# Ordering the sliding-window layer's rotated-query buffer after the residual-stream stores to DRAM

A Trainium2 kernel in raw Bass, reviewed for correctness before it was run.

## The reference

~~~python
import jax, jax.numpy as jnp
from jax import lax
import numpy as np
D_MODEL = 2048
BATCH = 1
SEQ = 512
DEPTH = 2
N_MIXERS = 2
BLOCK = 128
NEG_INF = -1e30
RMS_EPS = 1e-6
FOX_HEAD_DIM = 64
FOX_HEADS = D_MODEL // FOX_HEAD_DIM
FOX_WIDTH = FOX_HEADS * FOX_HEAD_DIM
FOX_IN = 4 * FOX_WIDTH + FOX_HEADS
SWA_HEAD_DIM = 64
SWA_Q_HEADS = D_MODEL // SWA_HEAD_DIM
SWA_KV_HEADS = SWA_Q_HEADS // 8
SWA_GROUP = SWA_Q_HEADS // SWA_KV_HEADS
SWA_WINDOW = 128
SWA_WIDTH = SWA_Q_HEADS * SWA_HEAD_DIM
SWA_KV_WIDTH = SWA_KV_HEADS * SWA_HEAD_DIM
SWA_IN = 2 * SWA_WIDTH + 2 * SWA_KV_WIDTH
ROPE_THETA = 500000.0
ROT_DIM = SWA_HEAD_DIM // 4
N_FOX_LAYERS = (DEPTH + 1) // 2
N_SWA_LAYERS = DEPTH // 2
def rmsnorm(x, g):
    x32 = x.astype(jnp.float32)
    y = x32 * lax.rsqrt(jnp.mean(x32 * x32, axis=-1, keepdims=True) + RMS_EPS)
    return (y * g.astype(jnp.float32)).astype(x.dtype)
def partial_rope(x, pos):
    half = ROT_DIM // 2
    inv_freq = ROPE_THETA ** (-jnp.arange(half, dtype=jnp.float32) / half)
    ang = pos[:, None] * inv_freq[None, :]
    cos = jnp.cos(ang)[None, :, None, :]
    sin = jnp.sin(ang)[None, :, None, :]
    x32 = x.astype(jnp.float32)
    x1, x2 = x32[..., :half], x32[..., half:ROT_DIM]
    rot = jnp.concatenate([x1 * cos - x2 * sin, x2 * cos + x1 * sin], axis=-1)
    return jnp.concatenate([rot.astype(x.dtype), x[..., ROT_DIM:]], axis=-1)
def fox_attention(q, k, v, log_f):
    B, S, H, d = q.shape
    nb = S // BLOCK
    scale = d ** -0.5
    c = jnp.cumsum(log_f, axis=1).transpose(0, 2, 1)
    kf = k.astype(jnp.float32)
    key_pos = jnp.arange(S)
    qb = q.reshape(B, nb, BLOCK, H, d).transpose(1, 0, 2, 3, 4)
    cb = c.reshape(B, H, nb, BLOCK).transpose(2, 0, 1, 3)
    def one_block(args):
        qi, ci, i = args
        s = jnp.einsum('bqhd,bkhd->bhqk', qi.astype(jnp.float32), kf) * scale
        s = s + ci[..., None] - c[:, :, None, :]
        qpos = i * BLOCK + jnp.arange(BLOCK)
        mask = key_pos[None, :] <= qpos[:, None]
        s = jnp.where(mask[None, None], s, NEG_INF)
        p = jax.nn.softmax(s, axis=-1).astype(v.dtype)
        return jnp.einsum('bhqk,bkhd->bqhd', p, v)
    out = lax.map(one_block, (qb, cb, jnp.arange(nb)))
    return out.transpose(1, 0, 2, 3, 4).reshape(B, S, H * d)
def swa_attention(q, k, v, sinks):
    B, S = q.shape[:2]
    nb = S // BLOCK
    scale = SWA_HEAD_DIM ** -0.5
    qb = q.reshape(B, nb, BLOCK, SWA_KV_HEADS, SWA_GROUP, SWA_HEAD_DIM)
    def band(t):
        tp = jnp.pad(t, ((0, 0), (BLOCK, 0), (0, 0), (0, 0)))
        tp = tp.reshape(B, nb + 1, BLOCK, SWA_KV_HEADS, SWA_HEAD_DIM)
        return jnp.concatenate([tp[:, :-1], tp[:, 1:]], axis=2)
    kw, vw = band(k), band(v)
    s = jnp.einsum('bnqhgd,bnkhd->bnhgqk', qb.astype(jnp.float32), kw.astype(jnp.float32)) * scale
    t_loc = jnp.arange(BLOCK)[:, None]
    j_loc = jnp.arange(2 * BLOCK)[None, :]
    diff = t_loc + BLOCK - j_loc
    key_abs = (jnp.arange(nb)[:, None, None] - 1) * BLOCK + j_loc[None]
    mask = (diff >= 0)[None] & (diff < SWA_WINDOW)[None] & (key_abs >= 0)
    s = jnp.where(mask[None, :, None, None], s, NEG_INF)
    sink = sinks.astype(jnp.float32).reshape(SWA_KV_HEADS, SWA_GROUP)[None, None, :, :, None, None]
    m = jnp.maximum(jnp.max(s, axis=-1, keepdims=True), sink)
    e = jnp.exp(s - m)
    denom = jnp.sum(e, axis=-1, keepdims=True) + jnp.exp(sink - m)
    p = (e / denom).astype(v.dtype)
    o = jnp.einsum('bnhgqk,bnkhd->bnqhgd', p, vw)
    return o.reshape(B, S, SWA_WIDTH)
def first_inputs(seed: int = 0) -> dict:
    key = jax.random.key(seed)
    ks = jax.random.split(key, 10)
    x = jax.random.normal(ks[0], (BATCH, SEQ, D_MODEL), jnp.float32)
    norm_g = 1.0 + 0.02 * jax.random.normal(ks[1], (DEPTH, D_MODEL), jnp.float32)
    fox_w_in = jax.random.normal(ks[2], (N_FOX_LAYERS, D_MODEL, FOX_IN), jnp.float32) * D_MODEL ** -0.5
    fox_b_f = (jnp.linspace(1.0, 6.0, FOX_HEADS, dtype=jnp.float32)[None, :]
               + 0.1 * jax.random.normal(ks[3], (N_FOX_LAYERS, FOX_HEADS), jnp.float32))
    fox_w_out = jax.random.normal(ks[4], (N_FOX_LAYERS, FOX_WIDTH, D_MODEL), jnp.float32) * FOX_WIDTH ** -0.5
    swa_w_in = jax.random.normal(ks[5], (N_SWA_LAYERS, D_MODEL, SWA_IN), jnp.float32) * D_MODEL ** -0.5
    swa_sinks = 0.5 * jax.random.normal(ks[6], (N_SWA_LAYERS, SWA_Q_HEADS), jnp.float32)
    swa_w_out = jax.random.normal(ks[7], (N_SWA_LAYERS, SWA_WIDTH, D_MODEL), jnp.float32) * SWA_WIDTH ** -0.5
    final_g = 1.0 + 0.02 * jax.random.normal(ks[8], (D_MODEL,), jnp.float32)
    return {"x": x, "norm_g": norm_g, "fox_w_in": fox_w_in, "fox_b_f": fox_b_f,
            "fox_w_out": fox_w_out, "swa_w_in": swa_w_in, "swa_sinks": swa_sinks,
            "swa_w_out": swa_w_out, "final_g": final_g}
def first_block(x, norm_g, fox_w_in, fox_b_f, fox_w_out, swa_w_in, swa_sinks, swa_w_out, final_g):
    B, S, _ = x.shape
    pos = jnp.arange(S, dtype=jnp.float32)
    for i in range(DEPTH):
        h = rmsnorm(x, norm_g[i])
        j = i // N_MIXERS
        if i % N_MIXERS == 0:
            p = h @ fox_w_in[j]
            W = FOX_WIDTH
            q = p[..., :W].reshape(B, S, FOX_HEADS, FOX_HEAD_DIM)
            k = p[..., W:2 * W].reshape(B, S, FOX_HEADS, FOX_HEAD_DIM)
            v = p[..., 2 * W:3 * W].reshape(B, S, FOX_HEADS, FOX_HEAD_DIM)
            gate = p[..., 3 * W:4 * W]
            log_f = jax.nn.log_sigmoid(p[..., 4 * W:].astype(jnp.float32) + fox_b_f[j].astype(jnp.float32))
            y = fox_attention(q, k, v, log_f)
            w_out = fox_w_out[j]
        else:
            p = h @ swa_w_in[j]
            WQ, WK = SWA_WIDTH, SWA_KV_WIDTH
            q = p[..., :WQ].reshape(B, S, SWA_Q_HEADS, SWA_HEAD_DIM)
            k = p[..., WQ:WQ + WK].reshape(B, S, SWA_KV_HEADS, SWA_HEAD_DIM)
            v = p[..., WQ + WK:WQ + 2 * WK].reshape(B, S, SWA_KV_HEADS, SWA_HEAD_DIM)
            gate = p[..., WQ + 2 * WK:]
            q = partial_rope(q, pos)
            k = partial_rope(k, pos)
            y = swa_attention(q, k, v, swa_sinks[j])
            w_out = swa_w_out[j]
        y = y * jax.nn.silu(gate)
        x = x + y @ w_out
    return rmsnorm(x, final_g)
DEPTH_2 = 1
CHUNK = 64
D_RWKV = D_MODEL // 2
D_HGRN = D_MODEL - D_RWKV
RWKV_HEAD = 64
RWKV_HEADS = D_RWKV // RWKV_HEAD
DECAY_RANK = max(32, int(round(1.8 * D_RWKV ** 0.5 / 32)) * 32)
A_RANK = max(32, int(round(1.8 * D_RWKV ** 0.5 / 32)) * 32)
VRES_RANK = max(32, int(round(1.3 * D_RWKV ** 0.5 / 32)) * 32)
HGRN_EXPAND = 128
HGRN_HEADS = D_HGRN // HGRN_EXPAND
HGRN_HEAD_V = D_HGRN // HGRN_HEADS
RWKV_COLS = 4 * D_RWKV + DECAY_RANK + A_RANK
HGRN_COLS = 4 * D_HGRN
IN_COLS = RWKV_COLS + HGRN_COLS
ALPHA = (2 * DEPTH_2) ** 0.25
BETA = (8 * DEPTH_2) ** -0.25
LN_EPS = 1e-5
GN_EPS = 64e-5
RMS_EPS_2 = 1e-5
LB_FLOOR = 1e-30
def _heads(t, n):
    return t.reshape(t.shape[:-1] + (-1, n))
def _layer_norm(x, w, b):
    x = x.astype(jnp.float32)
    mu = jnp.mean(x, -1, keepdims=True)
    var = jnp.mean(jnp.square(x - mu), -1, keepdims=True)
    return (x - mu) * lax.rsqrt(var + LN_EPS) * w + b
def _token_shift(y, mu):
    y_prev = jnp.pad(y, ((0, 0), (1, 0), (0, 0)))[:, :-1]
    return y + mu * (y_prev - y)
def _rwkv7_scan(r, w, k, v, a_vec, b_vec):
    Bsz, T, H, N = r.shape
    def step(S, inp):
        r_t, w_t, k_t, v_t, a_t, b_t = inp
        sa = jnp.einsum('bhij,bhj->bhi', S, a_t)
        S = S * w_t[:, :, None, :] + sa[..., None] * b_t[:, :, None, :] + v_t[..., None] * k_t[:, :, None, :]
        return S, jnp.einsum('bhij,bhj->bhi', S, r_t)
    S0 = jnp.zeros((Bsz, H, N, N), jnp.float32)
    xs = tuple(jnp.moveaxis(t, 1, 0) for t in (r, w, k, v, a_vec, b_vec))
    _, o = lax.scan(step, S0, xs)
    return jnp.moveaxis(o, 0, 1)
def _rwkv7_branch(rw, v_first, w0, w_up, a0, a_up, k_k, k_a, r_k, gn_w, gn_b, v_mix):
    r, k, v, z, wd, ad = jnp.split(
        rw, [D_RWKV, 2 * D_RWKV, 3 * D_RWKV, 4 * D_RWKV, 4 * D_RWKV + DECAY_RANK], axis=-1)
    w_raw = w0 + jnp.tanh(wd) @ w_up
    decay = jnp.exp(-jnp.exp(-jax.nn.softplus(-w_raw) - 0.5))
    a = jax.nn.sigmoid(a0 + ad @ a_up)
    if v_mix is None:
        v_first = v
    else:
        v0, v_down, v_up = v_mix
        v = v + (v_first - v) * jax.nn.sigmoid(v0 + (v @ v_down) @ v_up)
    kk = _heads(k * k_k, RWKV_HEAD)
    kk = kk / jnp.maximum(jnp.sqrt(jnp.sum(kk * kk, -1, keepdims=True)), 1e-12)
    k = k * (1.0 + (a - 1.0) * k_a)
    rh, kh, vh = _heads(r, RWKV_HEAD), _heads(k, RWKV_HEAD), _heads(v, RWKV_HEAD)
    ah = _heads(a, RWKV_HEAD)
    o = _rwkv7_scan(rh, _heads(decay, RWKV_HEAD), kh, vh, -kk, kk * ah)
    mu = jnp.mean(o, -1, keepdims=True)
    var = jnp.mean(jnp.square(o - mu), -1, keepdims=True)
    o = (o - mu) * lax.rsqrt(var + GN_EPS) * _heads(gn_w, RWKV_HEAD) + _heads(gn_b, RWKV_HEAD)
    o = o + jnp.sum(rh * kh * _heads(r_k, RWKV_HEAD), -1, keepdims=True) * vh
    return o.reshape(rw.shape[:-1] + (D_RWKV,)) * jax.nn.silu(z), v_first
def _hgrn2_chunkwise(q, log_f, k, i):
    Bsz, T, H, DK = q.shape
    DV = i.shape[-1]
    NC = T // CHUNK
    def to_chunks(t):
        return jnp.moveaxis(t.reshape(Bsz, NC, CHUNK, H, t.shape[-1]), 1, 0)
    causal = jnp.tril(jnp.ones((CHUNK, CHUNK), bool))[None, :, :, None, None]
    def step(S, inp):
        q_c, lf_c, k_c, i_c = inp
        b = jnp.cumsum(lf_c, axis=1)
        diff = b[:, :, None] - b[:, None, :]
        decay = jnp.where(causal, jnp.exp(jnp.where(causal, diff, 0.0)), 0.0)
        att = jnp.einsum('btshd,bshd->btsh', q_c[:, :, None] * decay, k_c)
        o_intra = jnp.einsum('btsh,bshv->bthv', att, i_c)
        o_inter = jnp.einsum('bthd,bhdv->bthv', q_c * jnp.exp(b), S)
        b_last = b[:, -1]
        k_dec = k_c * jnp.exp(b_last[:, None] - b)
        S = S * jnp.exp(b_last)[..., None] + jnp.einsum('bshd,bshv->bhdv', k_dec, i_c)
        return S, o_intra + o_inter
    S0 = jnp.zeros((Bsz, H, DK, DV), jnp.float32)
    _, o = lax.scan(step, S0, (to_chunks(q), to_chunks(log_f), to_chunks(k), to_chunks(i)))
    return jnp.moveaxis(o, 0, 1).reshape(Bsz, T, H, DV)
def _hgrn2_branch(hg, lb, g_norm_w):
    q, f_raw, i_in, z = jnp.split(hg, 4, axis=-1)
    q = jax.nn.silu(q)
    log_lb = jnp.log(jnp.maximum(lb, LB_FLOOR))
    log_f = jnp.logaddexp(log_lb, jnp.log1p(-lb) + jax.nn.log_sigmoid(f_raw))
    k = (1.0 - lb) * jax.nn.sigmoid(-f_raw)
    o = _hgrn2_chunkwise(_heads(q, HGRN_EXPAND), _heads(log_f, HGRN_EXPAND),
                         _heads(k, HGRN_EXPAND), _heads(i_in, HGRN_HEAD_V))
    o = o * lax.rsqrt(jnp.mean(o * o, -1, keepdims=True) + RMS_EPS_2)
    return o.reshape(hg.shape[:-1] + (D_HGRN,)) * g_norm_w * jax.nn.silu(z)
def second_inputs(seed: int = 0) -> dict:
    key = jax.random.key(seed)
    ks = jax.random.split(key, 24)
    L, L1 = DEPTH_2, DEPTH_2 - 1
    def nrm(k, shape, s):
        return s * jax.random.normal(k, shape, jnp.float32)
    x = nrm(ks[0], (BATCH, SEQ, D_MODEL), 1.0)
    col_scale = jnp.concatenate([
        jnp.ones((2 * D_RWKV,), jnp.float32), jnp.full((D_RWKV,), BETA, jnp.float32),
        jnp.ones((D_RWKV + DECAY_RANK + A_RANK,), jnp.float32),
        jnp.ones((2 * D_HGRN,), jnp.float32), jnp.full((D_HGRN,), BETA, jnp.float32),
        jnp.ones((D_HGRN,), jnp.float32)])
    w_in = nrm(ks[1], (L, D_MODEL, IN_COLS), D_MODEL ** -0.5) * col_scale
    shift_mu = jax.random.uniform(ks[2], (L, RWKV_COLS), jnp.float32)
    ramp = (jnp.arange(D_RWKV, dtype=jnp.float32) / (D_RWKV - 1)) ** 0.85
    w_decay0 = -6.0 + 5.0 * ramp + nrm(ks[3], (L, D_RWKV), 0.1)
    w_decay_up = nrm(ks[4], (L, DECAY_RANK, D_RWKV), 0.3 * DECAY_RANK ** -0.5)
    a0 = nrm(ks[5], (L, D_RWKV), 0.1)
    a_up = nrm(ks[6], (L, A_RANK, D_RWKV), 0.3 * A_RANK ** -0.5)
    k_k = 0.85 + nrm(ks[7], (L, D_RWKV), 0.05)
    k_a = 1.0 + nrm(ks[8], (L, D_RWKV), 0.05)
    r_k = nrm(ks[9], (L, D_RWKV), 0.1)
    ln_x_w = 1.0 + nrm(ks[10], (L, D_RWKV), 0.05)
    ln_x_b = nrm(ks[11], (L, D_RWKV), 0.02)
    v_mix0 = 1.0 + nrm(ks[12], (L1, D_RWKV), 0.1)
    v_mix_down = nrm(ks[13], (L1, D_RWKV, VRES_RANK), D_RWKV ** -0.5)
    v_mix_up = nrm(ks[14], (L1, VRES_RANK, D_RWKV), 0.3 * VRES_RANK ** -0.5)
    lb_logits = nrm(ks[15], (L, D_HGRN), 0.5)
    g_norm_w = 1.0 + nrm(ks[16], (L, D_HGRN), 0.05)
    w_out = nrm(ks[17], (L, D_MODEL, D_MODEL), BETA * D_MODEL ** -0.5)
    ln_w = 1.0 + nrm(ks[18], (L, D_MODEL), 0.05)
    ln_b = nrm(ks[19], (L, D_MODEL), 0.02)
    return {"x": x, "w_in": w_in, "shift_mu": shift_mu, "w_decay0": w_decay0,
            "w_decay_up": w_decay_up, "a0": a0, "a_up": a_up, "k_k": k_k, "k_a": k_a,
            "r_k": r_k, "ln_x_w": ln_x_w, "ln_x_b": ln_x_b, "v_mix0": v_mix0,
            "v_mix_down": v_mix_down, "v_mix_up": v_mix_up, "lb_logits": lb_logits,
            "g_norm_w": g_norm_w, "w_out": w_out, "ln_w": ln_w, "ln_b": ln_b}
def second_block(x, w_in, shift_mu, w_decay0, w_decay_up, a0, a_up, k_k, k_a, r_k, ln_x_w, ln_x_b,
              v_mix0, v_mix_down, v_mix_up, lb_logits, g_norm_w, w_out, ln_w, ln_b):
    out_dtype = x.dtype
    lb_sm = jax.nn.softmax(lb_logits.astype(jnp.float32), axis=0)
    lower_bounds = jnp.cumsum(lb_sm, axis=0) - lb_sm[0]
    h = x.astype(jnp.float32)
    v_first = None
    for l in range(DEPTH_2):
        proj = jnp.einsum('btd,dc->btc', h, w_in[l].astype(jnp.float32))
        rw = _token_shift(proj[..., :RWKV_COLS], shift_mu[l])
        hg = proj[..., RWKV_COLS:]
        v_mix = None if l == 0 else (v_mix0[l - 1], v_mix_down[l - 1], v_mix_up[l - 1])
        o_rwkv, v_first = _rwkv7_branch(rw, v_first, w_decay0[l], w_decay_up[l], a0[l], a_up[l],
                                        k_k[l], k_a[l], r_k[l], ln_x_w[l], ln_x_b[l], v_mix)
        o_hgrn = _hgrn2_branch(hg, lower_bounds[l], g_norm_w[l])
        y = jnp.einsum('btc,cd->btd', jnp.concatenate([o_rwkv, o_hgrn], axis=-1), w_out[l])
        h = _layer_norm(ALPHA * h + y, ln_w[l], ln_b[l])
    return h.astype(out_dtype)
def setup_inputs(seed=0):
    out = dict(first_inputs(seed))
    for name, value in second_inputs(seed + 1).items():
        if name != "x":
            out[name + "_2"] = value
    return out
def reference(
    x, norm_g, fox_w_in, fox_b_f, fox_w_out, swa_w_in, swa_sinks, swa_w_out, final_g, w_in_2,
    shift_mu_2, w_decay0_2, w_decay_up_2, a0_2, a_up_2, k_k_2, k_a_2, r_k_2, ln_x_w_2, ln_x_b_2,
    v_mix0_2, v_mix_down_2, v_mix_up_2, lb_logits_2, g_norm_w_2, w_out_2, ln_w_2, ln_b_2,
):
    x = first_block(
        x, norm_g, fox_w_in, fox_b_f, fox_w_out, swa_w_in, swa_sinks, swa_w_out, final_g,
    )
    return second_block(
        x, w_in_2, shift_mu_2, w_decay0_2, w_decay_up_2, a0_2, a_up_2, k_k_2, k_a_2, r_k_2,
        ln_x_w_2, ln_x_b_2, v_mix0_2, v_mix_down_2, v_mix_up_2, lb_logits_2, g_norm_w_2,
        w_out_2, ln_w_2, ln_b_2,
    )
_drawn_inputs = setup_inputs
def setup_inputs(seed=0):
    import zlib
    import numpy as np
    out = dict(_drawn_inputs(seed))
    spreads = {}
    factors = {'norm_g': 6.604,
     'swa_sinks': 34.329,
     'final_g': 2.683,
     'w_decay_up_2': 8.0,
     'a0_2': 7.577,
     'a_up_2': 2.82,
     'k_k_2': 45.332,
     'k_a_2': 6.186,
     'ln_x_w_2': 20.57,
     'ln_x_b_2': 47.664,
     'g_norm_w_2': 15.595,
     'ln_b_2': 2.809}
    for name, (base, spread) in spreads.items():
        noise = np.random.default_rng([zlib.crc32(name.encode()), seed]).standard_normal(out[name].shape)
        drawn = base * np.exp(spread * noise) if base else spread * noise
        out[name] = __import__('jax').numpy.asarray(drawn.astype(out[name].dtype))
    for name, factor in factors.items():
        out[name] = (out[name] * factor).astype(out[name].dtype)
    return out
~~~

## The kernel before

This version failed with a data race:

~~~text
RaceCondition: Single-core race (core 0)
WRITE(mc) without proper synchronization with prior op READ(mc) that updates x1_stored to 48, but this WRITE only waited on x1_stored >= 32. The prior op is SDMA packets on SWDGE queue 0 (qPoolDynamic) engines 0,1,2,3,4,5,6,7,8,9,10,11,12,13,14,15 (#44 on engine 0).
Prior Instruction I-22033 :  PL DMACopy wait:S[bank_free3]>=19 out=[dt.float32@x1_set+1024:[[2048, 128], [262144, 4], [1, 512]]] in=[dt.float32@mc_set+17920:[[22080, 128], [512, 4], [1, 512]]] queue=qPoolDynamic mode=Copy oob_is_err=True cce_op=AluOpType.bypass single_packet=False ant_dge_precooked=False  update:S[x1_stored]+=16
Current Instruction I-14480 : ACT Activation wait:S[q_turned]>=1 out=[dt.float32@mc_set+17920:[[22080, 128], [1, 512]]] in=[dt.float32@bank4_set:[[512, 128], [1, 512]], 0, 1, 0] func=ActivationFunctionType.Copy  update:S[q_out_act]++1
~~~

Parts that the change does not touch are left out, as marked.

~~~python
from contextlib import ExitStack
import numpy as np
import concourse.bass as bass
from concourse import mybir
F32 = mybir.dt.float32
F32R = mybir.dt.float32r
BF16 = mybir.dt.bfloat16
U8 = mybir.dt.uint8
ALU = mybir.AluOpType
ACT = mybir.ActivationFunctionType
AX_X = mybir.AxisListType.X
P = 128
D = 2048
SEQ = 512
TT = SEQ // P
KT = D // P
N = 512
HD = 64
GROUPS = D // N
GH = N // HD
HEADS = D // HD
PAIRS = HEADS // 2
SLOTS = 8
RW = 1024
CH = 128
NCH = SEQ // CH
LEVELS = 7
HALF = 256
RANK = 64
ROT = 8
ALPHA = 2.0 ** 0.25
NEG = -1e30
RMS_EPS = 1e-6
LN_EPS = 1e-5
GN_EPS = 64e-5
HGRN_EPS = 1e-5
LB_FLOOR = 1e-30
LB_SCALE = 2.0 ** 90
EXP_HALF = float(np.exp(-0.5))
BLOCK_SLOTS = KT // 2
FOX0, OUT0 = 0, PAIRS
KV = OUT0 + GROUPS
SWA0 = KV + 1
OUT1 = SWA0 + 2 * GROUPS
BLOCKS = OUT1 + GROUPS
BR_SLOTS, OUT_SLOTS = 4 * 8, 4 * 4
ALL_SLOTS = 2 * BR_SLOTS + OUT_SLOTS
NR, NH, LEAD = 5, 4, 2
UNITS0 = 8 * PAIRS
WORDS = 54848
def at(i, rate, k):
    return k if i is None else i * rate + k
def build(nc, a, out):
    with ExitStack() as ctx:
        def sb(name, shape, dt=F32):
            return ctx.enter_context(nc.sbuf_tensor(name, shape, dt))
        def sem(name):
            return ctx.enter_context(nc.semaphore(name))
        def twin(name, words):
            with nc.sbuf_tensor(name, [P, words], F32) as plain:
# ... lines 61 to 70 left out
        banks = [ctx.enter_context(nc.psum_tensor(f"bank{b}", [P, N], F32)) for b in range(8)]
# ... lines 72 to 125 left out
        def first_block():
# ... lines 127 to 129 left out
            HI_AT, AREA_AT = NR * 1024, (NR + NH) * 1024
# ... lines 131 to 183 left out
            res_in = [sem("res_in0"), sem("res_in1")]
            x1_turned, x1_sq, x1_stored = sem("x1_turned"), sem("x1_squared"), sem("x1_stored")
            ss_ready, rstd_ready, diag_ready = sem("row_squares"), sem("rstd_ready"), sem("diag_ready")
            kv_ready, krope, kd_ready = sem("kv_ready"), sem("k_rotated"), sem("k_doubled")
# ... lines 188 to 190 left out
            S_BANK, T_BANK, O_BANK = (banks[4], banks[5]), banks[6], banks[7]
            NORMAL = (1, 2, 3, 4, 5, 6, 7, 8, 9, 10)
            FIRST = (0, 0, 0, 1, 3, 5, 7, 8, 9, 10)
            LAST = (1, 3, 5, 7, 9, 10)
# ... lines 195 to 197 left out
            def swa_steps(g, s):
                rate = 5 if g == GROUPS - 1 else 3
                first = (s - 2) * rate
                return range(max(first, 0), max(min(first + rate, 36), 0))
# ... lines 202 to 354 left out
                            pe.wait_ge(y_hi_ready, KT * (b == OUT1) + kt + 1)
                            pe.wait_ge(y_lo_ready, KT * (b == OUT1) + kt + 1)
                    outp = OUT0 <= b < KV or b >= OUT1
                    by_channel = b < OUT0 or SWA0 <= b < OUT1 and (b - SWA0) % 2 == 1
                    g = (b - SWA0) // 2
                    for kt in products(pe, b, by_channel, y_hi if outp else h_hi, y_lo if outp else h_lo, needs):
                        if kt % 2:
                            continue
                        s = kt // 2
                        if b <= OUT0 + 1:
                            fox_pe_side(pe, b, s)
                        if OUT0 < b <= KV and s < 2:
                            for cc in (2 * s, 2 * s + 1):
                                x1_turn_pe(pe, b - OUT0 - 1, cc)
                        if b == KV and s == 5:
                            pe.wait_ge(diag_ready, 4)
                            for t in range(TT):
                                mm = pe.matmul(banks[4][:, t * P:(t + 1) * P], ones[:], diag[:, t, :], start=True, stop=True)
                            mm.then_inc(ss_done, 1)
                        if SWA0 <= b <= OUT1:
                            if (b - SWA0) % 2 == 1 and b < OUT1:
                                if s < 2:
                                    swa_turn_pe(pe, g, s)
                                swa_pe_side(pe, g, s)
                            elif g >= 1:
                                swa_pe_side(pe, g - 1, 8 + s)
                    if b == 0:
                        pe.wait_ge(acc_ready, KT - 1)
                        pe.matmul(T_BANK[:], ones[:], acc, start=True, stop=True).then_inc(ss_done, 1)
                        pe.wait_ge(wfg_ready, 1)
                        for kt in range(KT):
                            mm = pe.matmul(O_BANK[0:HEADS, :], w_f[:, kt, :], x_chan[:, kt, :], start=(kt == 0),
                                           stop=(kt == KT - 1))
                        mm.then_inc(f_done, 1)
            def split_act(act, s):
                if s < BLOCKS * BLOCK_SLOTS:
                    act.wait_ge(w_full[s % NR], 16 * (s // NR + 1))
                    if s >= NH:
                        act.wait_ge(w_free, s - NH + 2)
                    act.activation(w_high[:, s % NH, :, :], w_raw[:, s % NR, :, :], ACT.Copy).then_inc(w_hi, 1)
            def fox_step_act(act, c, k):
                n = 8 * c + k
                if k < 8:
                    nk = (k % TT + 1) * P
                    act.wait_ge(max_ready, n + 1)
                    if n >= 2:
                        act.wait_ge(t_done, n - 1)
                    act.activation(prob[:, n % 2, 0:nk], S_BANK[n % 2][:, 0:nk], ACT.Exp, bias=nmax[:, k:k + 1],
                                   accum_out=rsum[:, k:k + 1]).then_inc(p_exp, 1)
                if k == 3:
                    act.wait_ge(v_turned, c + 1)
                    act.activation(vt.rearrange("p t n -> p (t n)"), O_BANK[:], ACT.Copy).then_inc(v_out, 1)
                if 1 <= k <= 8 and k % 2:
                    fox_turn_out(act, c, k - 1)
                if k == 9:
                    act.wait_ge(o_out, c + 1)
                    act.activation(y_hi[:, c, :], gate2[:, c % 2, :], ACT.Copy).then_inc(y_hi_ready, 1)
            def fox_turn_out(eng, c, k):
                n, b = 8 * c + k, k % TT
                eng.wait_ge(t_done, n + 1)
                to = probt[:, 0:b + 1, b * P:(b + 1) * P]
                frm = T_BANK[:, 0:(b + 1) * P].rearrange("p (k q) -> p k q", q=P)
                (eng.tensor_copy(to, frm) if eng is nc.vector else eng.activation(to, frm, ACT.Copy)).then_inc(t_out, 1)
            def swa_step_act(act, g, k):
                n, b = UNITS0 + 32 * g + k, k % TT
                if k < 32:
                    nk = keys(b)[1]
                    act.wait_ge(max_ready, n + 1)
                    if n >= 2:
                        act.wait_ge(t_done, n - 1)
                    act.activation(sprob[:, n % 2, 0:nk], S_BANK[n % 2][:, 0:nk], ACT.Exp, bias=nmax2[:, n % 8:n % 8 + 1],
                                   accum_out=rsum[:, n % 8:n % 8 + 1]).then_inc(p_exp, 1)
                    h = GH * g + k // TT
                    act.activation(esink[:, n % 8:n % 8 + 1], nmax2[:, n % 8:n % 8 + 1], ACT.Exp,
                                   bias=sinkb[:, h:h + 1]).then_inc(wsink, 1)
                if 1 <= k <= 32 and k % 2:
                    swa_turn_out(act, g, k - 1)
                if k >= 10 and k % 8 == 2:
                    p = (k - 10) // 8
                    act.wait_ge(pv_done, HEADS + 8 * g + 2 * p + 2)
                    act.activation(o_raw[:, p, :], O_BANK[:], ACT.Copy).then_inc(o_out, 1)
            def swa_turn_out(eng, g, k):
                n, b = UNITS0 + 32 * g + k, k % TT
                nk = keys(b)[1]
                eng.wait_ge(t_done, n + 1)
                to, frm = sprobt[:, b, 0:nk], T_BANK[:, 0:nk]
                (eng.tensor_copy(to, frm) if eng is nc.vector else eng.activation(to, frm, ACT.Copy)).then_inc(t_out, 1)
            def swa_y_act(act, g, p):
                act.wait_ge(wy, 4 * g + p + 1)
                act.activation(y_hi[:, 4 * g + p, :], sgate[:, p, :], ACT.Copy).then_inc(y_hi_ready, 1)
            def swa_y_steps(g, s):
                if g == GROUPS - 1:
                    return {9: (0, 1), 10: (2, 3)}.get(s, ())
                return {10: (0,), 11: (1,), 13: (2,), 14: (3,)}.get(s, ())
            def swa_turned_act(act, g):
                for ct in (0, 2):
                    act.wait_ge(q_turned, 4 * g + ct + 1)
                    act.activation(qt[:, ct, :], S_BANK[0][:], ACT.Copy).then_inc(q_out[0], 1)
                act.wait_ge(k_turned, g + 1)
                act.activation(kzs[0:HD, 0, :], T_BANK[0:HD, :], ACT.Copy).then_inc(k_out[0], 1)
            def first_act(act):
                for s in range(LEAD):
                    split_act(act, s)
                act.wait_ge(par_in, 16 * 4)
                for b in range(BLOCKS):
                    g = (b - SWA0) // 2
                    for s in range(BLOCK_SLOTS):
                        if b == 0:
                            for kt in ((0, 1, 2, 3) if s == 0 else (2 * s + 2, 2 * s + 3) if s < 7 else ()):
                                if kt % 2 == 0:
                                    act.wait_ge(x_in[kt // 4], 32)
                                act.activation(h_hi[:, kt, :], x_chan[:, kt, :], ACT.Copy,
                                               scale=gains_t[:, 0, kt:kt + 1]).then_inc(h_hi_ready, 1)
                                if kt >= 3:
                                    act.wait_ge(acc_ready, kt - 2)
                                act.activation(acc if kt == 0 else sq[:, kt % 2, :], x_chan[:, kt, :],
                                               ACT.Square).then_inc(sq_ready, 1)
                        split_act(act, BLOCK_SLOTS * b + s + LEAD)
                        if b <= OUT0 + 1:
                            for c in (b - 2, b - 1):
                                if 0 <= c < PAIRS:
                                    for k in steps_at(c, s + 8 * (b - 1 - c)):
                                        fox_step_act(act, c, k)
                            if 1 <= b <= OUT0 and s == 0:
                                act.wait_ge(bank_free[1], b)
                                act.activation(sig, gate2[:, (b - 1) % 2, :], ACT.Sigmoid).then_inc(sig_done, 1)
                        if b == 1 and s == 0:
                            act.wait_ge(f_abs, 2)
                            act.activation(f1[0:HEADS, :], f1[0:HEADS, :], ACT.Exp, scale=-1.0).then_inc(f_log, 1)
                            act.wait_ge(f_log, 1)
                            act.activation(f1[0:HEADS, :], f1[0:HEADS, :], ACT.Ln, bias=1.0).then_inc(f_log, 1)
                        if OUT0 < b <= KV:
                            n = b - OUT0 - 1
                            if s < 2:
                                for cc in (2 * s, 2 * s + 1):
                                    kt = 4 * n + cc
                                    act.wait_ge(x1_turned, kt + 1)
                                    act.activation(h_hi[:, kt, :], banks[4 + cc][:], ACT.Copy,
                                                   scale=gains_t[:, 1, kt:kt + 1]).then_inc(h_hi_ready, 1)
                            elif s == 2:
                                for t in range(TT):
                                    if n + t:
                                        act.wait_ge(x1_sq, 4 * n + t)
                                    act.activation(junk, xb[n % 2][:, t, :], ACT.Square,
                                                   accum_out=ssq[:, t, n:n + 1]).then_inc(x1_sq, 1)
                        if b == KV and s == 3:
                            act.wait_ge(ss_ready, 1)
                            act.activation(root4, ss4, ACT.Sqrt, bias=eps[RMS_EPS], scale=1.0 / D).then_inc(rb_root, 1)
                        if b == KV and s == 5:
                            act.wait_ge(ss_done, 2)
                            act.activation(rb, banks[4][:], ACT.Copy).then_inc(rb_ready, 1)
                        if SWA0 <= b <= OUT1:
                            if (b - SWA0) % 2 == 1 and b < OUT1:
                                if s == 1:
                                    swa_turned_act(act, g)
                                for k in swa_steps(g, s):
                                    swa_step_act(act, g, k)
                            elif g >= 1:
                                if s == 0:
                                    for p in range(4):
                                        act.wait_ge(bank_free[p], b)
                                        if p >= 2:
                                            act.wait_ge(wgate, 4 * (g - 1) + p - 1)
                                        act.activation(sgs[:, p % 2, :], sgate[:, p, :], ACT.Sigmoid).then_inc(wsig, 1)
                                for k in swa_steps(g - 1, 8 + s):
                                    swa_step_act(act, g - 1, k)
                                for p in swa_y_steps(g - 1, 8 + s):
                                    swa_y_act(act, g - 1, p)
                    if b == 0:
                        act.wait_ge(ss_done, 1)
                        act.activation(rb, T_BANK[:], ACT.Sqrt, bias=eps[RMS_EPS], scale=1.0 / D).then_inc(rb_root, 1)
                    if b == KV:
                        act.wait_ge(rstd_ready, 1)
                        for t in range(TT):
                            act.wait_ge(gemm_done, 4 * b + t + 1)
                            act.activation(kvtok[:, t, :], banks[t][:], ACT.Copy, scale=rstd4[:, t:t + 1]
                                           ).then_inc(bank_free[t], 1)
                    if SWA0 <= b < OUT1 and (b - SWA0) % 2 == 0:
                        act.wait_ge(rstd_ready, 2)
                        if g:
                            act.wait_ge(wy, 4 * g)
                        for t in (0, 2):
                            act.wait_ge(gemm_done, 4 * b + t + 1)
                            act.activation(qtok[:, t, :], banks[t][:], ACT.Copy, scale=rstd8[:, t:t + 1]
                                           ).then_inc(bank_free[t], 1)
            def split_dve(dve, s):
                if s < BLOCKS * BLOCK_SLOTS:
                    dve.wait_ge(w_hi, s + 1)
                    dve.tensor_tensor(w_low[:, s % NR, :, :], w_raw[:, s % NR, :, :], w_high[:, s % NH, :, :].bitcast(F32),
                                      ALU.subtract).then_inc(w_lo, 1)
            def fox_step_dve(dve, st, c, k):
                n = 8 * c + k
                if k < 8:
                    nk = (k % TT + 1) * P
                    dve.wait_ge(s_done, n + 1)
                    dve.tensor_reduce(nmax[:, k:k + 1], S_BANK[n % 2][:, 0:nk], AX_X, ALU.max, negate=True
                                      ).then_inc(max_ready, 1)
                if 1 <= k <= 8 and k % 2 == 0:
                    fox_turn_out(dve, c, k - 1)
                if k < 8:
                    dve.wait_ge(p_exp, n + 1)
                    st(dve.reciprocal(rden[:, k:k + 1], rsum[:, k:k + 1]))
                    dve.tensor_scalar(prob[:, n % 2, 0:nk], prob[:, n % 2, 0:nk], rden[:, k:k + 1], None, ALU.mult
                                      ).then_inc(p_norm, 1)
                if k == 9:
                    dve.wait_ge(pv_done, 2 * c + 2)
                    dve.wait_ge(gate_ready, c + 1)
                    dve.tensor_tensor(gate2[:, c % 2, :], O_BANK[:], gate2[:, c % 2, :], ALU.mult).then_inc(o_out, 1)
                    dve.wait_ge(y_hi_ready, c + 1)
                    dve.tensor_tensor(y_lo[:, c, :], gate2[:, c % 2, :], y_hi[:, c, :].bitcast(F32), ALU.subtract
                                      ).then_inc(y_lo_ready, 1)
            def fox_take(dve, st, c):
                if c == 0:
                    dve.wait_ge(rb_root, 1)
                    dve.reciprocal(rb, rb).then_inc(rb_ready, 1)
                    dve.wait_ge(rb_ready, 1)
                dve.wait_ge(gemm_done, 4 * c + 1)
                if c:
                    dve.wait_ge(v_turned, c)
                dve.tensor_tensor(v_raw, banks[0][:], rb, ALU.mult).then_inc(bank_free[0], 1)
                dve.wait_ge(gemm_done, 4 * c + 2)
                dve.tensor_tensor(gate2[:, c % 2, :], banks[1][:], rb, ALU.mult).then_inc(bank_free[1], 1)
                dve.wait_ge(gemm_done, 4 * c + 3)
                if c:
                    dve.wait_ge(s_done, 8 * c)
                st(dve.tensor_tensor(kz[0:HD, 0, :], banks[2][0:HD, :], rb[0:HD, :], ALU.mult))
                dve.tensor_tensor(kz[HD:P, 1, :], banks[2][HD:P, :], rb[HD:P, :], ALU.mult).then_inc(bank_free[2], 1)
                dve.wait_ge(gemm_done, 4 * c + 4)
                st(dve.scalar_tensor_tensor(qz[0:HD, 0, :], banks[3][0:HD, :], 0.125, rb[0:HD, :], ALU.mult, ALU.mult))
                dve.scalar_tensor_tensor(qz[HD:P, 1, :], banks[3][HD:P, :], 0.125, rb[HD:P, :], ALU.mult, ALU.mult
                                         ).then_inc(bank_free[3], 1)
            def fox_gate(dve, c):
                dve.wait_ge(sig_done, c + 1)
                dve.tensor_tensor(gate2[:, c % 2, :], gate2[:, c % 2, :], sig, ALU.mult).then_inc(gate_ready, 1)
            def forget_dve(dve, st):
                h = slice(0, HEADS)
                dve.wait_ge(f_done, 1)
                dve.tensor_tensor(f0[h, :], O_BANK[h, :], rb[h, :], ALU.mult).then_inc(f_abs, 1)
                dve.wait_ge(f_abs, 1)
                st(dve.tensor_scalar(f0[h, :], f0[h, :], b_f[h, :], None, ALU.add))
                st(dve.tensor_scalar(f1[h, :], f0[h, :], -1.0, None, ALU.mult))
                dve.tensor_tensor(f1[h, :], f1[h, :], f0[h, :], ALU.max).then_inc(f_abs, 1)
                st(dve.tensor_scalar(f2[h, :], f0[h, :], 0.0, None, ALU.min))
                st(dve.memset(f3[h, :], 1.0))
                dve.wait_ge(f_log, 2)
                st(dve.tensor_tensor(f2[h, :], f1[h, :], f2[h, :], ALU.subtract))
                dve.tensor_tensor_scan(f_c[h, :], f3[h, :], f2[h, :], 0.0, ALU.mult, ALU.add).then_inc(fc_ready, 1)
            def rope(dve, st, x, heads):
                x1, x2 = x[:, :, :, 0:ROT], x[:, :, :, ROT:2 * ROT]
                cs = cos_.unsqueeze(2).broadcast_to([P, TT, heads, ROT])
                sn = sin_.unsqueeze(2).broadcast_to([P, TT, heads, ROT])
                v = [r[:, 0:TT * heads * ROT].rearrange("p (t h r) -> p t h r", t=TT, h=heads) for r in ropes]
                st(dve.tensor_tensor(v[0], x1, cs, ALU.mult))
                st(dve.tensor_tensor(v[1], x2, sn, ALU.mult))
                st(dve.tensor_tensor(v[2], x2, cs, ALU.mult))
                st(dve.tensor_tensor(v[3], x1, sn, ALU.mult))
                st(dve.tensor_tensor(x1, v[0], v[1], ALU.subtract))
                return dve.tensor_tensor(x2, v[2], v[3], ALU.add)
            def swa_step_dve(dve, st, g, k):
                n, b = UNITS0 + 32 * g + k, k % TT
                i = slice(n % 8, n % 8 + 1)
                if k < 32:
                    nk = keys(b)[1]
                    h = GH * g + k // TT
                    dve.wait_ge(s_done, n + 1)
                    st(dve.tensor_reduce(nmax[:, i], S_BANK[n % 2][:, 0:nk], AX_X, ALU.max, negate=True))
                    dve.tensor_tensor(nmax2[:, i], nmax[:, i], nsinkb[:, h:h + 1], ALU.min).then_inc(max_ready, 1)
                if 1 <= k <= 32 and k % 2 == 0:
                    swa_turn_out(dve, g, k - 1)
                if k < 32:
                    dve.wait_ge(p_exp, n + 1)
                    dve.wait_ge(wsink, n + 1)
                    st(dve.tensor_tensor(den[:, i], rsum[:, i], esink[:, i], ALU.add))
                    st(dve.reciprocal(rden[:, i], den[:, i]))
                    dve.tensor_scalar(sprob[:, n % 2, 0:nk], sprob[:, n % 2, 0:nk], rden[:, i], None, ALU.mult
                                      ).then_inc(p_norm, 1)
            def swa_turned_dve(dve, g):
                for ct in (1, 3):
                    dve.wait_ge(q_turned, 4 * g + ct + 1)
                    dve.tensor_copy(qt[:, ct, :], S_BANK[1][:]).then_inc(q_out[1], 1)
                dve.wait_ge(k_turned, g + 1)
                dve.tensor_copy(kzs[HD:P, 1, :], T_BANK[HD:P, :]).then_inc(k_out[1], 1)
            def swa_y_dve(dve, g, p):
                dve.wait_ge(o_out, PAIRS + 4 * g + p + 1)
                dve.wait_ge(wgate, 4 * g + p + 1)
                dve.tensor_tensor(sgate[:, p, :], sgate[:, p, :], o_raw[:, p, :], ALU.mult).then_inc(wy, 1)
                dve.wait_ge(y_hi_ready, KT + 4 * g + p + 1)
                dve.tensor_tensor(y_lo[:, 4 * g + p, :], sgate[:, p, :], y_hi[:, 4 * g + p, :].bitcast(F32), ALU.subtract
                                  ).then_inc(y_lo_ready, 1)
            def first_dve(dve, st):
                st(dve.memset(ones[:], 1.0))
                st(dve.memset(kz, 0.0))
                st(dve.memset(qz, 0.0))
                st(dve.memset(qz[HD:HD + 1, 0, :], 1.0))
                dve.memset(qz[0:1, 1, :], 1.0).then_inc(zeroed, 1)
                split_dve(dve, 0)
                dve.wait_ge(par_in, 16 * 4)
                dve.tensor_tensor(w_f, w_f, gains_t[:, 0, :].unsqueeze(2).broadcast_to([P, KT, HEADS]), ALU.mult
                                  ).then_inc(wfg_ready, 1)
                st(dve.tensor_scalar(nsinkb, sinkb, -1.0, None, ALU.mult))
                for s in range(1, LEAD):
                    split_dve(dve, s)
                for b in range(BLOCKS):
                    g = (b - SWA0) // 2
                    for s in range(BLOCK_SLOTS):
                        if b == 0:
                            for kt in ((0, 1, 2, 3) if s == 0 else (2 * s + 2, 2 * s + 3) if s < 7 else ()):
                                dve.wait_ge(h_hi_ready, kt + 1)
                                dve.scalar_tensor_tensor(h_lo[:, kt, :], x_chan[:, kt, :], gains_t[:, 0, kt:kt + 1],
                                                         h_hi[:, kt, :].bitcast(F32), ALU.mult, ALU.subtract
                                                         ).then_inc(h_lo_ready, 1)
                                if kt:
                                    dve.wait_ge(sq_ready, kt + 1)
                                    if kt >= 2:
                                        dve.wait_ge(acc_ready, kt - 1)
                                    dve.tensor_tensor(acc, acc, sq[:, kt % 2, :], ALU.add).then_inc(acc_ready, 1)
                        split_dve(dve, BLOCK_SLOTS * b + s + LEAD)
                        if b <= OUT0 + 1:
                            for c in (b - 2, b - 1):
                                if 0 <= c < PAIRS:
                                    for k in steps_at(c, s + 8 * (b - 1 - c)):
                                        fox_step_dve(dve, st, c, k)
                            if b == 1 and s == 0:
                                forget_dve(dve, st)
                            if 1 <= b <= OUT0 and s == 0:
                                fox_gate(dve, b - 1)
                        if OUT0 < b <= KV:
                            n = b - OUT0 - 1
                            if s < 2:
                                for cc in (2 * s, 2 * s + 1):
                                    kt = 4 * n + cc
                                    dve.wait_ge(h_hi_ready, KT + kt + 1)
                                    dve.scalar_tensor_tensor(h_lo[:, kt, :], banks[4 + cc][:], gains_t[:, 1, kt:kt + 1],
                                                             h_hi[:, kt, :].bitcast(F32), ALU.mult, ALU.subtract
                                                             ).then_inc(h_lo_ready, 1)
                        if b == KV and s == 3:
                            dve.wait_ge(x1_sq, 16)
                            dve.tensor_reduce(ss4, ssq, AX_X, ALU.add).then_inc(ss_ready, 1)
                        if b == KV and s == 4:
                            dve.wait_ge(rb_root, 2)
                            dve.reciprocal(rstd4, root4).then_inc(rstd_ready, 1)
                            dve.wait_ge(rstd_ready, 1)
                            dve.tensor_scalar(rstd8, rstd4, 0.125, None, ALU.mult).then_inc(rstd_ready, 1)
                            for t in range(TT):
                                dve.tensor_scalar(diag[:, t, :], ident[:], rstd4[:, t:t + 1], None, ALU.mult
                                                  ).then_inc(diag_ready, 1)
                        if SWA0 <= b <= OUT1:
                            if b == SWA0 and s == 0:
                                dve.wait_ge(rope_in, 32)
                                for t in range(TT):
                                    dve.wait_ge(bank_free[t], KV + 1)
                                rope(dve, st, kvtok[:, :, 0:4 * HD].rearrange("p t (h d) -> p t h d", h=GROUPS), GROUPS
                                     ).then_inc(krope, 1)
                                dve.wait_ge(krope, 1)
                                st(dve.memset(kzs, 0.0))
                            if (b - SWA0) % 2 == 1 and b < OUT1:
                                if s == 1:
                                    swa_turned_dve(dve, g)
                                for k in swa_steps(g, s):
                                    swa_step_dve(dve, st, g, k)
                            elif g >= 1:
                                if s == 0:
                                    for p in range(4):
                                        dve.wait_ge(wsig, 4 * (g - 1) + p + 1)
                                        dve.tensor_tensor(sgate[:, p, :], sgate[:, p, :], sgs[:, p % 2, :], ALU.mult
                                                          ).then_inc(wgate, 1)
                                for k in swa_steps(g - 1, 8 + s):
                                    swa_step_dve(dve, st, g - 1, k)
                                for p in swa_y_steps(g - 1, 8 + s):
                                    swa_y_dve(dve, g - 1, p)
                        if s == BLOCK_SLOTS - 1:
                            if b < OUT0:
                                fox_take(dve, st, b)
# ... lines 728 to 764 left out
            def first_pool(pool):
# ... lines 766 to 775 left out
                for c in range(PAIRS):
# ... lines 777 to 779 left out
                    pool.dma_start(kz[0:1, 1, :], f_c[2 * c + 1:2 * c + 2, :]).then_inc(fc_in, 16)
                for n in range(GROUPS):
                    for t in range(TT):
                        pool.wait_ge(bank_free[t], OUT0 + n + 1)
                    pool.dma_start(x1_rows[:, :, n * N:(n + 1) * N], xb[n % 2]).then_inc(x1_stored, 16)
                    if n < 2:
                        pool.wait_ge(x1_stored, 16 * (n + 1))
                        pool.wait_ge(x1_sq, 4 * n + 4)
                        pool.wait_ge(x1_turned, 4 * n + 4)
                        pool.dma_start(xb[n], x_rows[:, :, (n + 2) * N:(n + 3) * N]).then_inc(res_in[n], 16)
                pool.wait_ge(x1_stored, 16 * GROUPS)
                pool.wait_ge(y_lo_ready, 2 * KT)
                for n in range(GROUPS):
                    if n >= 2:
                        for t in range(TT):
# ... lines 795 to 797 left out
        def second_block():
# ... lines 799 to 809 left out
            PE_T, ACT_T, DVE_T = Tally(), Tally(), Tally()
# ... lines 811 to 940 left out
            res_in = sem("res2_in")
            res = Carve(ws)(GROUPS, TT, N)
            def outp_pool(pool, n):
                frm = a["x2"]
                for g in range(GROUPS):
                    pool.dma_start(res[:, g, :, :], frm.rearrange("(t p) n -> p t n", p=P)[:, :, g * N:(g + 1) * N]
                                   ).then_inc(res_in, 16)
# ... lines 948 to 950 left out
            HI_SLOTS = 2
            y_hi = ws_split[:, 8192:16384].rearrange("p (k s) -> p k s", k=KT)
            w_hi = ws_split[:, 16384:16384 + HI_SLOTS * 4 * N].rearrange("p (s w) -> p s w", s=HI_SLOTS)
            OUT_AT = (ALL_SLOTS - OUT_SLOTS,)
            def outp_pe(pe, n, y_lo):
                assert PE_T.slots == OUT_AT[n]
                y_lo = chan(y_lo)
                with pe.Fori(0, GROUPS // 2) as i:
                    for k in range(2):
                        for kt in range(KT):
# ... lines 961 to 985 left out
            def outp_act(act, n, y):
                for c in range(4):
                    act.activation(y_hi[:, 4 * c:4 * c + 4, :], chan(y)[:, 4 * c:4 * c + 4, :], ACT.Copy
                                   ).then_inc(y_hi_ready, 1)
                with act.Fori(0, GROUPS // 2) as i:
                    for s in range(8):
                        act.wait_ge(w_full[s], at(i, 16, OUT_AT[n] // SLOTS * 16 + 16))
# ... lines 993 to 995 left out
            def outp_dve(dve, n, y, y_lo, dst):
# ... lines 997 to 1004 left out
                low(0)
                for g in range(GROUPS):
                    for s in range(4 * g + 1, min(4 * g + 5, OUT_SLOTS)):
                        low(s)
                    if g == 0:
                        dve.wait_ge(res_in, 16 * GROUPS * (n + 1))
                    for t in range(TT):
                        job = TT * g + t
# ... lines 1013 to 1017 left out
            CT = HALF // P
            NH = HALF // HD
# ... lines 1020 to 1084 left out
            ROUNDS = RW // HALF
            RJ, RT_ = (16, 16), 8
            CHUNK = [(f"G{h}", 2 + h % 2, "dve") for h in range(NH)] + [("L", 4, "dve")]
# ... lines 1088 to 1090 left out
            CN = {"pe": len(CHUNK), "act": sum(e == "act" for *_, e in CHUNK), "dve": sum(e == "dve" for *_, e in CHUNK)}
            CBANK = {name: banks[b] for name, b, _ in CHUNK}
# ... lines 1093 to 1222 left out
            AHEAD = {(c, lv): 2 * c + k for c in range(NCH) for k, lv in ((-1, 2), (0, 5)) if 2 * c + k >= 0}
# ... lines 1224 to 1423 left out
            HJ, HT = (10, 10), 4
# ... lines 1425 to 1743 left out
        CONSTS = 7 * 16
# ... lines 1745 to 1765 left out
def kernel(**inputs):
# ... lines 1767 to 1786 left out
    pair = [fw[:, j * D:(j + 1) * D].reshape(D, PAIRS, 1, P) for j in (2, 3, 1, 0)]
    swa = [sw[:, j:j + D].reshape(D, GROUPS, 1, N) for j in (0, D + 2 * GROUPS * HD)]
    w1 = np.concatenate([
        blocks(np.concatenate(pair, axis=2).reshape(D, -1)), blocks(x["fox_w_out"][0]),
        blocks(sw[:, D:D + 2 * GROUPS * HD]), blocks(np.concatenate(swa, axis=2).reshape(D, -1)),
        blocks(x["swa_w_out"][0])])
    assert w1.shape[0] == BLOCKS * BLOCK_SLOTS
# ... lines 1794 to 1801 left out
    ROUNDS_ = RW // HALF
# ... lines 1803 to 1819 left out
    arrays = {
# ... lines 1821 to 1828 left out
        "eps": np.tile(np.array([[RMS_EPS, LN_EPS, GN_EPS, HGRN_EPS]], np.float32), (P, 1)),
# ... lines 1830 to 1832 left out
        "reset": np.tile((np.arange(SEQ) % CH != 0).astype(np.float32)[None], (P, 1)),
# ... lines 1834 to 1836 left out
    for name, v in arrays.items():
        v = np.ascontiguousarray(v)
        given[f"in_{name}"] = v
        a[name] = nc.dram_tensor(f"in_{name}", v.shape, mybir.dt.from_np(v.dtype), kind="ExternalInput").ap()
    a["x1"] = nc.dram_tensor("x1", [SEQ, D], F32).ap()
    a["x2"] = nc.dram_tensor("x2", [SEQ, D], F32).ap()
    out = nc.dram_tensor("out_0", [SEQ, D], F32, kind="ExternalOutput").ap()
# ... lines 1844 to 1847 left out
~~~

## The change

The transposed query buffer `qt` of the sliding-window layer shares SBUF with `xb`, the staging tile whose contents the Pool queue stores to `x1`. The change makes the scalar and vector engines wait until all four `x1` stores have completed before they write `qt` for the first group. Later writes on both engines follow in program order, so one wait per engine should cover the whole layer.

~~~diff
--- before.py
+++ after.py
@@ -446,8 +446,10 @@
                 if g == GROUPS - 1:
                     return {9: (0, 1), 10: (2, 3)}.get(s, ())
                 return {10: (0,), 11: (1,), 13: (2,), 14: (3,)}.get(s, ())
             def swa_turned_act(act, g):
+                if g == 0:
+                    act.wait_ge(x1_stored, 16 * GROUPS)
                 for ct in (0, 2):
                     act.wait_ge(q_turned, 4 * g + ct + 1)
                     act.activation(qt[:, ct, :], S_BANK[0][:], ACT.Copy).then_inc(q_out[0], 1)
                 act.wait_ge(k_turned, g + 1)
@@ -628,8 +630,10 @@
                     st(dve.reciprocal(rden[:, i], den[:, i]))
                     dve.tensor_scalar(sprob[:, n % 2, 0:nk], sprob[:, n % 2, 0:nk], rden[:, i], None, ALU.mult
                                       ).then_inc(p_norm, 1)
             def swa_turned_dve(dve, g):
+                if g == 0:
+                    dve.wait_ge(x1_stored, 16 * GROUPS)
                 for ct in (1, 3):
                     dve.wait_ge(q_turned, 4 * g + ct + 1)
                     dve.tensor_copy(qt[:, ct, :], S_BANK[1][:]).then_inc(q_out[1], 1)
                 dve.wait_ge(k_turned, g + 1)
~~~

## The check

The check is the build for the chip, then a run in the instruction-level simulator with its race detector on. The run must end, and the outputs must be finite and agree with the reference within bounds. The ways it can end:

A. it passes
B. a data race: two accesses to the same memory (SBUF, PSUM or DRAM) that nothing orders, a PSUM bank conflict among them
C. a semaphore race: a wait that different increments can meet, or an increment or clear that is not ordered with a wait and can change what the wait sees
D. deadlock or hang: instructions wait on each other for ever, whether the build finds the cycle, the simulator stops, or the run times out
E. NaN or inf turns up in an output or on the way
F. wrong values: finite, but they differ from the reference by more than the check allows
G. a read of memory that was never written or still holds another tile's data, or an access out of bounds
H. the build refuses the kernel: no space, an operand or instruction that the hardware rules do not allow, or a check of the builder such as low-precision accumulation
I. the chip stops the program with an error

## The review, before the run

**The reported race.** The offending write is `qt[:, 0, :]` at `mc+17920`. The open reader is the third `x1` store (n = 2), which reads `xb[0]` and brings `x1_stored` to 48. Inside its store loop Pool waits on the first two stores only (`if n < 2`), and its later wait for `x1_stored` 64 is passed on to neither ACT nor DVE before `qt`, so nothing ordered the writes of `qt` after stores 2 and 3. Both writers of `qt` now wait for `x1_stored >= 64`: ACT for slices 0 and 2, DVE for 1 and 3. Four stores of 16 make exactly 64. Waiting for the full total is sound with two stores in flight, as the Trainium skill's "DMA: Bandwidth & Descriptors" page requires. Closed.

**Can the new wait hang?** Store n needs `bank_free[t] >= OUT0 + n + 1`, so store 3 is released by the evacuation of block `KV - 1`. The waits between stores use `x1_sq` and `x1_turned` counts of 4 and 8, both reached in the output blocks. Nothing on Pool before store 3 needs block `SWA0 + 1`. Safe.

**Other users of `xb`.**
- ACT's squares are closed by `x1_sq` 16, then `ss_ready`.
- PE's transposes are closed by `x1_turned` and `h_hi_ready`.
- Later ACT or DVE writes over `xb[1]` follow the same two waits in program order.
- The reload for `OUT1` waits for `x1_stored` 64 and `y_lo_ready` 32, after the layer's last reads.

**Side banks.** ACT reads `T_BANK[0:HD]` while DVE reads `T_BANK[HD:P]`. The quadrants are disjoint, which the skill's "PSUM — Partial Sum Buffer" page allows. `qt` takes even slices from bank 4 and odd ones from bank 5.

**Counters past this point.** The earlier failure stopped at the first `qt` write, so that failing run did not validate the window steps. Unit numbers there start at `UNITS0 = 8 * PAIRS = 128`.
- `max_ready`, `p_exp` and `p_norm` each get 8 increments per pair over 16 pairs in the visible Fox code, so they stand at 128 and `n + 1` is right. `t_out` also reaches 128. `s_done` and `t_done` are used with the same numbering.
- `pv_done` (offset `HEADS`), `o_out` (offset `PAIRS`) and `y_hi_ready` (offset `KT`) carry correct offsets.
- `wsig`, `wgate` and `wy` belong to this layer and are waited with small counts such as `4 * g + p + 1`.
- `wsink` does not fit. Its only visible increment is on the `esink` activation in `swa_step_act`, once per unit for k < 32. `fox_step_act` never raises it. The DVE side says `dve.wait_ge(wsink, n + 1)` with `n = UNITS0 + 32 * g + k`.

**Trip g = 0, k = 0.**
1. n = 128. DVE reduces, takes the min and raises `max_ready` to 129.
2. ACT runs the exponential (`p_exp` 129), then `esink`, and `wsink` becomes 1.
3. DVE passes `p_exp >= 129` and blocks on `wsink >= 129`.
4. ACT's next unit waits for `max_ready >= 130`, which only the blocked DVE can raise.
5. PE starves on `p_norm`, and the weight split on DVE stops as well.

The whole layer would raise `wsink` only 4 × 32 = 128 times, so 129 is out of reach even in total. An alias could rescue this only if it stood at 128 after Fox and gained exactly one increment per window unit. The visible per-unit semaphores already have their own window increments, so an alias would count twice. The declaration is hidden, which is the remaining doubt.

**Reuse rings.** `sprob[n % 2]` is guarded by `t_done >= n - 1`. `nmax2`, `rsum` and `esink` at `n % 8` are guarded by the DVE/ACT handshake. Safe.

**Numerics.** `nmax2 = min(-max, -sink)`, the sink term is `exp(sink - m)`, and the denominator includes it. This matches the reference.

**Least trusted place:** the `wsink` wait in `swa_step_dve`.

Chances: A 14%, B 13%, C 2%, D 64%, E 1%, F 3%, G 2%, H 1%, I 0%.

Forecast: D

## The result

The version deadlocked.

~~~text
DeadlockException: Deadlock detected!
simulate(): machine quiescent with 10 timeline(s) still parked — deadlock:
  core 0 I-14494: parked on SemWait { wait: SyncWait { sync_type: semaphore, id: 145, ant_name: Some("row_max"), wait_mode: sem_ge_imm, wait_value: Some(130), wait_reg: None }, receive_overhead_ns: 4 }
  core 0 I-18089: parked on SemWait { wait: SyncWait { sync_type: semaphore, id: 173, ant_name: Some("swa_sink"), wait_mode: sem_ge_imm, wait_value: Some(129), wait_reg: None }, receive_overhead_ns: 7 }
  core 0 I-18091: parked on DeviceAcquire { device: Engine { engine: DVE, component: WAIT_STAGE }, role: OTHER, parts: DeviceParts { mask: 65535, mode: 0 } }
  core 0 I-18093: parked on DeviceAcquire { device: Engine { engine: DVE, component: WAIT_STAGE }, role: OTHER, parts: DeviceParts { mask: 65535, mode: 0 } }
  core 0 I-18095: parked on DeviceAcquire { device: Engine { engine: DVE, component: WAIT_STAGE }, role: OTHER, parts: DeviceParts { mask: 65535, mode: 0 } }
  core 0 I-18097: parked on DeviceAcquire { device: Engine { engine: DVE, component: WAIT_STAGE }, role: OTHER, parts: DeviceParts { mask: 65535, mode: 0 } }
  core 0 I-18099: parked on DeviceAcquire { device: Engine { engine: DVE, component: WAIT_STAGE }, role: OTHER, parts: DeviceParts { mask: 65535, mode: 0 } }
  core 0 I-22043: parked on SemWait { wait: SyncWait { sync_type: semaphore, id: 153, ant_name: Some("y_low"), wait_mode: sem_ge_imm, wait_value: Some(32), wait_reg: None }, receive_overhead_ns: 8 }
  core 0 I-429: parked on SemWait { wait: SyncWait { sync_type: semaphore, id: 114, ant_name: Some("w_free"), wait_mode: sem_ge_imm, wait_value: Some(180), wait_reg: None }, receive_overhead_ns: 0 }
  core 0 I-7009: parked on SemWait { wait: SyncWait { sync_type: semaphore, id: 147, ant_name: Some("p_normed"), wait_mode: sem_ge_imm, wait_value: Some(129), wait_reg: None }, receive_overhead_ns: 12 }
  Core 0: DVE waits for ACT, ACT waits for DVE.
  The program has branches, so an instruction said to be still to come may never run.
  Core 0: DVE is stuck at I-18089 (TensorTensor, kernel.py:629): swa_sink (Sem173) is 1 and must be >= 129. ACT I-14496 (Activation, kernel.py:428) would add 1, but comes 2 instructions after I-14494, where ACT is stuck; 126 more instructions would add to it.
  Core 0: ACT is stuck at I-14494 (EventSemaphore, just before kernel.py:425): row_max (Sem145) is 129 and must be >= 130. DVE I-18097 (TensorTensor, kernel.py:623) would add 1, but comes 4 instructions after I-18089, where DVE is stuck; 126 more instructions would add to it.
[cut]
~~~

## The repair

A later version passed the same check. Against the failing version:

~~~diff
--- before.py
+++ after.py
@@ -619,19 +619,19 @@
                     nk = keys(b)[1]
                     h = GH * g + k // TT
                     dve.wait_ge(s_done, n + 1)
                     st(dve.tensor_reduce(nmax[:, i], S_BANK[n % 2][:, 0:nk], AX_X, ALU.max, negate=True))
                     dve.tensor_tensor(nmax2[:, i], nmax[:, i], nsinkb[:, h:h + 1], ALU.min).then_inc(max_ready, 1)
                 if 1 <= k <= 32 and k % 2 == 0:
                     swa_turn_out(dve, g, k - 1)
                 if k < 32:
                     dve.wait_ge(p_exp, n + 1)
-                    dve.wait_ge(wsink, n + 1)
+                    dve.wait_ge(wsink, n - UNITS0 + 1)
                     st(dve.tensor_tensor(den[:, i], rsum[:, i], esink[:, i], ALU.add))
                     st(dve.reciprocal(rden[:, i], den[:, i]))
                     dve.tensor_scalar(sprob[:, n % 2, 0:nk], sprob[:, n % 2, 0:nk], rden[:, i], None, ALU.mult
                                       ).then_inc(p_norm, 1)
             def swa_turned_dve(dve, g):
                 if g == 0:
                     dve.wait_ge(x1_stored, 16 * GROUPS)
                 for ct in (1, 3):
                     dve.wait_ge(q_turned, 4 * g + ct + 1)
~~~

## Why

**The fault.** It is one wait in `swa_step_dve`: `dve.wait_ge(wsink, n + 1)` with `n = UNITS0 + 32 * g + k`. `UNITS0 = 8 * PAIRS` is 128. The window units are therefore numbered after the 128 Fox units, eight per pair over 16 pairs.

That numbering fits semaphores which both layers raise, such as `max_ready`, `p_exp` and `p_norm`. It does not fit `wsink`. In the code printed, its only increment is on the `esink` activation in `swa_step_act`, under `if k < 32`. `fox_step_act` never raises it, so it enters the window layer at 0.

**Order of events at g = 0.** `swa_steps(0, 2)` gives k = 0, 1, 2.

- DVE, unit k = 0 (n = 128), in code order: the reduce, then the `nmax2` tensor_tensor that takes `max_ready` to 129, then the wait `p_exp >= 129`, then the wait `wsink >= 129`, then the `den` add, `reciprocal` and `tensor_scalar`. The increment of `max_ready` to 130 comes after these, in unit k = 1.
- ACT, unit k = 0: it waits for `max_ready >= 129`, runs the exponential (`p_exp` 129), then the `esink` activation, and `wsink` becomes 1. In unit k = 1 it first waits for `max_ready >= 130`. The next `wsink` increment stands after that wait.

DVE now waits for a `wsink` value that ACT has not given, and ACT waits for a `max_ready` value that stands later in DVE's code. The tool reports this pair: `swa_sink (Sem173) is 1 and must be >= 129` at `kernel.py:629`, and `row_max (Sem145) is 129 and must be >= 130`.

The cycle is only the visible form. The tool counts one increment done, one in I-14496 and `126 more instructions`. That is at most 128, so 129 is out of reach in any order.

Other parked waits follow. `p_normed` at 129 needs the `tensor_scalar` of this unit. `y_low` at 32 matches `pool.wait_ge(y_lo_ready, 2 * KT)`, which needs the window layer to finish.

**What the change did.** It did not create this wait. The version before stopped with a race at a first-group write of `qt`, ahead of the window steps. With the new `x1_stored` waits the run shown reports no race and reaches unit 0. Pool is parked at the `y_low` wait, which stands after its own wait for `x1_stored` 64, so the new waits can be met.

**The repair.** The single line `dve.wait_ge(wsink, n - UNITS0 + 1)` asks for 1 at the first unit and 128 at the last (g = 3, k = 31). That is exactly one per `esink` activation. ACT issues these in unit order, so the n-th value still means that this unit's `esink` is written before `den` reads it.

The ordering is kept rather than dropped, so this is a cure. The later version passed. The `x1_stored` wait visible in the repair's context is unchanged and has nothing to do with the deadlock.

**Not settled.** The declaration of `wsink` and the issuer of the parked `w_free` wait are not printed. Neither alters the account. The diff printed is against the failing version and changes this one line.

## On a chip

It would hang on a chip too: the wait asks for 129 and the program can raise the semaphore at most 128 times. This rests on the counts in the code and the tool message, and on the Trainium skill's "Debugging Trainium Hangs" page, which lists unsatisfiable semaphore waits among the causes of hangs. No chip run is shown.

## The review in hindsight

The review named the cause and the letter. The deciding step was to go past the reported race with "that failing run did not validate the window steps" and then to check each semaphore's starting value against the global unit number.

Listing `max_ready`, `p_exp` and `p_norm` at 128 after Fox, and finding that "`fox_step_act` never raises it" for `wsink`, exposed the one mismatch. The trip for k = 0 gave the same numbers as the tool: `wsink` 1 against 129, and `max_ready` 129 against 130. The total of 4 × 32 = 128 showed that no schedule could rescue the wait.

It kept one doubt open, that the hidden declaration might alias another semaphore. The tool's separate name `swa_sink` and its value of 1 close that. No real flaw shows in the steps that led to the forecast.

## What to carry to other kernels

When two phases share a running index, check each semaphore waited on with that index for where its count starts. One that is raised only in the second phase, once per index, needs the first phase's offset taken off.

Compare the largest value waited for with the total that the program can add to the semaphore from its starting value; if the wait is larger, no ordering can meet it. After a fix for an early failure, trace the code beyond the old stopping point, because the failing run did not exercise it.
